# A change to a kernel

A Trainium2 kernel in raw Bass. Each change is traced through the code before it is run; then its result is given, and at the end why.

## The inputs

From the reference program:

~~~python
D_MODEL = 1024
BATCH = 1
SEQ = 512
DEPTH = 2
N_EVEN = (DEPTH + 1) // 2
N_ODD = DEPTH // 2
GLA_HEADS = 4
GLA_DK = 64
GLA_DV = 128
GLA_GATE_RANK = 16
GLA_GATE_TAU = 16.0
GLA_CHUNK = 64
DSA_HEADS = 4
DSA_HEAD_DIM = 128
IDX_HEADS = 8
IDX_DIM = 64
DSA_TOPK = 256
POOL_WINDOWS = (2, 4, 8, 16)
POOL_GROUPS = 4
POOL_CH = 128
SB_HEADS = 4
SB_HEAD_DIM = 128
BLOCK_Q = 128
ROPE_THETA = 10000.0
NORM_EPS = 1e-6
D_FF = ((8 * D_MODEL + 3 * 256 - 1) // (3 * 256)) * 256
AB_SPLITS = (GLA_HEADS * GLA_DK, GLA_HEADS * GLA_DK, GLA_HEADS * GLA_DV, GLA_GATE_RANK,
             GLA_HEADS * GLA_DV,
             DSA_HEADS * DSA_HEAD_DIM, DSA_HEADS * DSA_HEAD_DIM, DSA_HEADS * DSA_HEAD_DIM,
             IDX_HEADS * IDX_DIM, IDX_DIM, IDX_HEADS)
AB_IN = sum(AB_SPLITS)
D_MIX_AB = GLA_HEADS * GLA_DV + DSA_HEADS * DSA_HEAD_DIM
CD_SPLITS = (POOL_GROUPS * POOL_CH, SB_HEADS * SB_HEAD_DIM, SB_HEADS * SB_HEAD_DIM,
             SB_HEADS * SB_HEAD_DIM)
def setup_inputs(seed=0):
    out = dict(first_inputs(seed))
    for name, value in second_inputs(seed + 1).items():
        if name != "x":
            out[name + "_2"] = value
    return out
def setup_inputs(seed=0):
    import zlib
    import numpy as np
    out = dict(_drawn_inputs(seed))
    spreads = {}
    factors = {'gla_gate_b': 8.0,
     'gla_out_norm': 2.89,
     'dsa_q_norm': 8.0,
     'dsa_k_norm': 8.0,
     'sb_q_norm': 6.277,
     'sb_k_norm': 6.545,
     'diff_lambda_2': 6.458,
     'diff_subln_w_2': 7.854,
     'norm2_w_2': 3.494,
     'final_norm_w_2': 2.838}
    for name, (base, spread) in spreads.items():
        noise = np.random.default_rng([zlib.crc32(name.encode()), seed]).standard_normal(out[name].shape)
        drawn = base * np.exp(spread * noise) if base else spread * noise
        out[name] = __import__('jax').numpy.asarray(drawn.astype(out[name].dtype))
    for name, factor in factors.items():
        out[name] = (out[name] * factor).astype(out[name].dtype)
    return out
~~~

## The kernel

This version passes the check below. Parts that the changes do not touch are left out, as marked.

~~~python
import numpy as np
from contextlib import ExitStack
import concourse.bass as bass
from concourse import mybir
F32 = mybir.dt.float32
F32R = mybir.dt.float32r
I32 = mybir.dt.int32
ALU = mybir.AluOpType
ACT = mybir.ActivationFunctionType
AX = mybir.AxisListType.X
P = 128
D = 1024
KC = D // P
S = 512
NT = S // P
META = 16
SM = S + META
UNIT = 1024
# ... lines 19 to 25 left out
GH, GDK, GDV, GRANK, GCH = 4, 64, 128, 16, 64
NCH = S // GCH
DH = 4
IH, IDIM = 8, 64
TOPK = 128
RH, RDV = 4, 256
FH, FHD = 8, 64
# ... lines 33 to 36 left out
NEG = -1.0e30
# ... lines 38 to 40 left out
def _lay(table, *items):
    at = 0
    for name, width in items:
        table[name] = (at, at + width)
        at += width
    return at
NC_A = _lay(_C, ("ident", P), ("swap128", P), ("swap64", P), ("tri_bias", P), ("gla_mask", P),
            ("after", P), ("strict", P), ("chunk_carry", S), ("invf", 2), ("sign", 2), ("pool_rc", 64))
_E = {}
NC_B = _lay(_E, ("decay", RH * SM), ("dist", SM))
_V = {}
NV = _lay(_V, ("mix_norm", 2 * KC), ("ffn_norm", 2 * KC), ("ada_b", 2 * 48), ("c", KC), ("gate_b", 2),
          ("gla_out", 1), ("dsa_q", 1), ("dsa_k", 1), ("pool_scale", 4), ("sb_q", 1), ("sb_k", 1),
          ("norm1", KC), ("conv", 3 * KC), ("subln", 1), ("norm2", KC), ("final", KC), ("lam", 4))
ADA_UNITS = 4
ADA_FIRST = 2 * D // S
ADA_REST = 6
ADA_LATE = FF // 2 - 1
# ... lines 59 to 67 stand in the diff
LATE_TILES = [*(("qk", t) for t in (0, 4, 1, 5, 2, 6, 3, 7)), *(("gr", t) for t in range(4))]
QK_TILES = [t for name, t in LATE_TILES if name == "qk"]
ATT_AT, GO_AT, GO_SUM_AT = (9, 13, 17, 20), (11, 15, 19, 23), (12, 16, 20, 24)
KV_AT = (3, 5)
REST_SUM_AT = (9, 13, 17, 21)
STEPS = [(i, hd) for hd in range(DH) for i in range(NT)]
# ... lines 74 to 79 left out
def build(nc, A, plan):
    ctx = ExitStack()
    with ctx:
# ... lines 83 to 85 left out
        def sem(name):
            if name not in sems:
                sems[name] = ctx.enter_context(nc.semaphore(name))
            return sems[name]
# ... lines 90 to 93 left out
        full = [sem(f"full{b}") for b in range(8)]
        drained = [sem(f"drained{b}") for b in range(8)]
# ... lines 96 to 109 left out
        small = sb("small", [P, 64])
        sq = sb("sq", [P, 2, S])
        rs = sb("rs", [P, 2, S])
# ... lines 113 to 117 left out
        ps = ctx.enter_context(nc.psum_tensor("ps", [P, 8, S], F32))
# ... lines 119 to 123 left out
        h2_hi = f32r("h2_hi", hbuf_at, KC, SM)
        h2_lo = f32r("h2_lo", big_at, KC, SM)
        uppers = f32r("uppers", big_at + 4 * KC * SM, RING, UNIT)
        lowers = f32r("lowers", ring_at, RING, UNIT)
        AFTER_UPPERS = KC * SM + RING * UNIT
# ... lines 129 to 141 left out
        def C(name):
            return consts[:, _C[name][0]:_C[name][1]]
        def V(name, i=0, n=1):
            a = _V[name][0] + i
            return vecs[:, a:a + n]
        def area(start, *items):
            out, at = {}, start
# ... lines 149 to 159 left out
        eps_col, one_col = small[:, 0:1], small[:, 1:2]
        neg_lam, subln_s, sbq_s = small[:, 2:3], small[:, 3:4], small[:, 4:5]
# ... lines 162 to 186 left out
        L1, at1 = area(AFTER_UPPERS, ("qk", 8, S), ("sv", NT, S), ("u", 4, SM), ("s", 2, SM),
# ... lines 188 to 190 left out
        B1, _ = area(at1, ("L", 4, S), ("nl", 4, S), ("lb", 4, S), ("w", 4, S))
        RET, atd = area(AFTER_UPPERS, ("rg", 8, S), ("rq", 4, S), ("rk", 4, SM), ("dq", 8, S), ("dk", 8, SM),
                        ("rv", NT, D), ("rvm", D), ("dist", SM))
        R2, _ = area(atd, ("decay", RH, SM), ("sT", 2, S))
        merged = area(atd, ("merged", KC, S))[0]["merged"]
        rg_at = big_at + 4 * AFTER_UPPERS
        dq_at = rg_at + 4 * (8 * S + 4 * S + 4 * SM)
        ret_lo = f32r("ret_lo", rg_at, 8, S)
        rq_hi = f32r("rq_hi", rg_at + 4 * 8 * S, 4, S)
        rk_hi = f32r("rk_hi", rg_at + 4 * 12 * S, 4, SM)
        cv_hi = f32r("cv_hi", rg_at, 8, S)
        cv_lo = f32r("cv_lo", rg_at + 4 * 8 * S, 8, S)
        cv = big[:, AFTER_UPPERS + 8 * S:AFTER_UPPERS + 16 * S].rearrange("p (a b) -> p a b", b=S)
        od_hi = f32r("od_hi", dq_at, 8, S)
        od_lo = f32r("od_lo", dq_at + 4 * 8 * S, 8, SM)
        def ret_hi(k):
            return rq_hi[:, k // 2, :] if k % 2 == 0 else rk_hi[:, k // 2, 0:S]
        DF = {"dq": RET["dq"], "dk": RET["dk"], "dv": RET["rv"], "dvm": RET["rvm"]}
        flat = xres.rearrange("p a b -> p (a b)")
        F2 = {"L": flat[:, 0:4 * SM].rearrange("p (a b c) -> p a b c", b=2, c=SM),
# ... lines 211 to 216 stand in the diff
        last_tile = {}
        shift_uses = {"f0": 1, "n1": 2, "f1": 3}
        full_count = {}
        by_unit = {}
        def ready(eng, name, i=None):
            b, k = uses[name]
            if name in by_unit:
                read, n, step = by_unit[name]
                eng.wait_ge(read, n if i is None else i * step + n)
            else:
                eng.wait_ge(full[b], full_count[name])
            return b
        def was_drained(eng, name, i=None):
            b, k = uses[name]
            eng.wait_ge(drained[b], k + 1 if i is None else i + (k + 1))
        def x_chunk(eng, st, k):
            b, use = uses[(st, "y", k % 4)]
            eng.wait_ge(drained[b], use + k // 4 + 1)
# ... lines 235 to 237 left out
        nuse = [0] * 8
        nfull = [0] * 8
        @block.tensor
        def _(pe):
            def claim(b, name, unit_ends=False):
                if nuse[b]:
                    pe.wait_ge(drained[b], nuse[b])
                uses[name] = (b, nuse[b])
                nuse[b] += 1
                if not unit_ends:
                    nfull[b] += 1
                    full_count[name] = nfull[b]
# ... lines 250 to 261 left out
            def products(out, s, k, hi, lo, start, stop):
                upper, lower = uppers[:, s, k * P:(k + 1) * P], lowers[:, s, k * P:(k + 1) * P]
                pe.matmul(out, upper, hi, start=start, stop=False)
                pe.matmul(out, upper, lo, start=False, stop=False)
                return pe.matmul(out, lower, hi, start=False, stop=stop)
# ... lines 267 to 270 left out
            def h2_halves(k):
                return h2_hi[:, k, META:SM], h2_lo[:, k, META:SM]
            def fm_tile(name, b, rhs, st=None, halfway=None):
                claim(b, name, True)
                s = unit()
                with_unit(name)
                for k in range(KC):
                    if halfway is not None and k == KC // 2:
                        halfway()
                    if st is not None:
                        normed(st, k)
                    mm = products(ps[:, b, :], s, k, *rhs(k), k == 0, k == KC - 1)
                mm.then_inc(emptied[s], 1)
            def square_sum(st):
# ... lines 285 to 288 left out
                pe.matmul(ps[:, 6, :], ones[:, :], sq[:, 1, :], start=False, stop=True).then_inc(full[6], 1)
            def raw_tile(st, n, b, s, raw, shifted):
                if shifted:
# ... lines 292 to 297 left out
                    for k in range(KC):
                        for w in (uppers, lowers):
                            pe.matmul(ps[:, bank, 2 * (n % 2):2 * (n % 2) + 2], w[:, s, k * P:(k + 1) * P], shift_halves[:, k, :],
                                      start=k == 0 and w is uppers, stop=k == KC - 1 and w is lowers,
                                      skip_group_check=True)
# ... lines 303 to 317 left out
            def wide_tile(name, b, st=None):
# ... lines 319 to 322 left out
                for k in range(KC):
                    if st is not None:
                        normed(st, k)
                    for n in range(2):
                        at = slice(n * SM // 2, (n + 1) * SM // 2)
# ... lines 328 to 330 left out
            def tm_group(name, off, meta=None, first=4, between=None):
                for j in range(4):
# ... lines 333 to 335 left out
                    for kk in range(2):
# ... lines 337 to 340 left out
                        hi, lo = (h2_hi[:, k, :], h2_lo[:, k, :]) if off else (x_hi[:, k, :], x_lo[:, k, :])
# ... lines 342 to 352 left out
            def column_sum(name, b, src, sem_in, count, n=S):
                claim(b, name)
                pe.wait_ge(sem_in, count)
                pe.matmul(ps[:, b, 0:n], ones[:, :], src, start=True, stop=True).then_inc(full[b], 1)
# ... lines 357 to 407 left out
            for g in range(ADA_FIRST - 1):
                pe.wait_ge(sem("first_made"), g + 1)
                for c in range(NT):
                    at = (KC + g) * NT + c
# ... lines 412 to 520 left out
            for k in range(KC):
                normed("n0", k)
                rows = slice(k * P, k * P + GRANK + IH)
# ... lines 524 to 687 left out
            for g in range(4):
# ... lines 689 to 691 left out
                pe.matmul(ps[:, 7 - g % 2, :], poolw[:, g, :], L1["pooled"][:, g % 2, :],
                          start=True, stop=True).then_inc(full[7 - g % 2], 1)
            def sb_scores(hd):
                for j in reversed(range(NT)):
# ... lines 696 to 698 left out
                    pe.matmul(ps[:, j, 0:S - j * P], L1["qk"][:, 4 + hd, j * P:(j + 1) * P],
                              L1["qk"][:, hd, j * P:S], start=True, stop=True).then_inc(full[j], 1)
            sb_scores(0)
            for hd in range(DH):
                for n, j in enumerate(reversed(range(NT))):
# ... lines 704 to 707 left out
                    for jj in range(j + 1, NT):
                        mm = pe.matmul(ps[:, 4 + n % 2, (jj - j) * P:S - j * P], ones[:, :],
                                       B1["nl"][:, jj, 0:S - jj * P], start=False, stop=True,
                                       skip_group_check=True)
                    mm.then_inc(full[4 + n % 2], 1)
# ... lines 713 to 716 left out
                for j in range(NT):
                    mm = pe.matmul(ps[:, 6 + hd % 2, j * P:S], L1["sv"][:, j, hd * P:(hd + 1) * P],
                                   B1["w"][:, j, 0:S - j * P], start=j == 0, stop=True,
                                   skip_group_check=True)
                mm.then_inc(full[6 + hd % 2], 1)
# ... lines 722 to 737 left out
                    fm_tile(("dq", t), 2 + t % 2, h2_halves)
                else:
                    wide_tile(("dk", t - 8), 2)
            def ret_scores(n):
# ... lines 742 to 745 left out
                pe.matmul(ps[0:kp, n % 2, 0:S - q0], RET["rk"][:, hd, k0:k0 + kp], RET["rq"][:, hd, q0:S],
                          start=True, stop=True).then_inc(full[n % 2], 1)
            def ret_mean(hd):
# ... lines 749 to 752 left out
                mm.then_inc(full[6], 1)
            def ret_var(hd):
# ... lines 755 to 758 left out
                mm.then_inc(full[7], 1)
            for hd in range(RH):
                for j in range(-1, NT):
# ... lines 762 to 774 left out
                    was_drained(pe, ("rs", hd, j))
                    for v in range(2):
                        c = hd * RDV + v * P
                        vt = RET["rvm"][0:META, c:c + P] if j < 0 else RET["rv"][:, j, c:c + P]
                        mm = pe.matmul(ps[:, 4 + v, q0:S], vt, R2["sT"][0:kp, n % 2, 0:S - q0],
                                       start=j < 0, stop=True, skip_group_check=True)
                        if j == NT - 1:
                            mm.then_inc(full[4 + v], 1)
                        elif v == 1:
                            mm.then_inc(sem("ret_used"), 1)
            tm_group(("fv", 0), META, meta=4, first=0,
                     between=lambda m: {2: ret_mean, 4: ret_var}[m](RH - 1) if m in (2, 4) else None)
# ... lines 787 to 799 stand in the diff
                        mm.then_inc(emptied[s], 1)
            branch("br0", lambda k: (ret_hi(k), ret_lo[:, k, :]), "br0", lambda: pe.wait_ge(sem("ret_out"), 8))
            claim(7, "lam")
# ... lines 803 to 813 stand in the diff
                    q = DF["dq"][r:r + FHD, hd, i * P:(i + 1) * P]
                    mm = pe.matmul(ps[:, m, 0:(i + 1) * P], q, DF["dk"][r:r + FHD, hd, META:META + (i + 1) * P],
                                   start=True, stop=True)
                mm.then_inc(full[0], 1)
                claim(2, ("fsm", n))
# ... lines 819 to 837 stand in the diff
                    claim(6, ("fo", hd))
                was_drained(pe, ("fptm", n))
                o = ps[:, 6, i * P:(i + 1) * P]
                pe.matmul(o, DF["dvm"][0:META, hd * P:(hd + 1) * P], F2["PTm"][0:META, n % 2, :],
                          start=True, stop=True, skip_group_check=True)
                for j in range(i + 1):
                    mm = pe.matmul(o, DF["dv"][:, j, hd * P:(hd + 1) * P], F2["PT"][:, n % 2, j * P:(j + 1) * P],
                                   start=False, stop=True, skip_group_check=True)
                if i == NT - 1:
                    mm.then_inc(full[6], 1)
                else:
                    mm.then_inc(sem("diff_pv"), 1)
# ... lines 850 to 890 stand in the diff
                stream("up2", half * HALF2, HALF2)
                slot = ring_loop(HALF2 // 4, 4)
                take = bank_loop(HALF2 // 4, range(4), [(st, "up", q) for q in range(4)])
                if half == 0:
                    for q in range(4):
                        take(0, q)
                        raw_tile("f2", q, q, slot(0, q), x_halves, False)
                with pe.Fori(1 - half, HALF2 // 4) as i:
                    for q in range(4):
                        take(i, q)
                        s = slot(i, q)
                        for k in range(KC):
                            mm = products(ps[:, q, :], s, k, x_hi[:, k, :], x_lo[:, k, :], k == 0, k == KC - 1)
                        mm.then_inc(emptied[s], 1)
                stream("down2", half * KC * 2, KC * 2)
                slot = ring_loop(2, 8)
                hidden = {HALF2 - 4 + b: (drained[b], nuse[b]) for b in range(4)}
# ... lines 908 to 941 left out
        def _(act):
            chain = [0]
            def link(ins):
                chain[0] += 1
                ins.then_inc(sem("act_chain"), 1)
                act.wait_ge(sem("act_chain"), chain[0])
            def f(out, in_, func, **kw):
                return act.activation(out, in_, func, **kw)
            def drain(ins, b):
                return ins.then_inc(drained[b], 1)
            def drain_link(ins, name):
                drain(ins, uses[name][0])
                was_drained(act, name)
# ... lines 955 to 961 left out
            f(cond[:, :], V("c", 0, KC), ACT.Silu).then_inc(sem("cond_ready"), 1)
            def tables():
                act.preload_act_table_set("natural_log_exp_and_others")
            def rstd(out, name, count, done):
                b = ready(act, name)
                drain_link(f(out, ps[:, b, 0:out.shape[-1]], ACT.Ln, scale=1.0 / count, bias=eps_col), name)
                f(out, out, ACT.Exp, scale=-0.5).then_inc(done, 1)
            def square(st, y, k):
# ... lines 970 to 974 left out
                f(sq[:, k % 2, :], xres[:, k, :], ACT.Square).then_inc(sem("x_squared"), 1)
            def scale(st, k, weight):
# ... lines 977 to 981 left out
                f(ps[:, TEMP[k % 2], :], xres[:, k, :], ACT.Copy, scale=weight[:, k:k + 1]).then_inc(sem("x_scaled"), 1)
# ... lines 983 to 1124 left out
                  accum_out=L0["stat"][:, n % 2, 1:2]).then_inc(sem("dsa_exp"), 1)
# ... lines 1126 to 1194 left out
            for t in range(4):
                act.wait_ge(sem("u_scaled"), t + 1)
                b = uses[("u", t)][0]
                drain(f(L1["u"][:, t, META:SM], ps[:, b, :], ACT.Identity, bias=first_bias[:, t:t + 1]), b)
            def sqk_rstd(t):
                if t >= 2:
                    act.wait_ge(sem("sqk_normed"), t - 1)
                rstd(rs[:, t % 2, :], ("sqk_ss", t), P, sem("sqk_rs"))
            for t in range(8):
                b = ready(act, ("sqk", t))
                drain_link(f(L1["qk"][:, t, :], ps[:, b, :], ACT.Copy), ("sqk", t))
                if t >= 2:
                    ready(act, ("sqk_ss", t - 2))
                f(sq[:, t % 2, :], L1["qk"][:, t, :], ACT.Square).then_inc(sem("sqk_squared"), 1)
# ... lines 1209 to 1211 left out
            for g in range(4):
                b = ready(act, ("py", g))
                drain(f(L1["mix"][:, g, :], ps[:, b, :], ACT.Copy, scale=V("pool_scale", g)), b)
            def sb_log(hd):
                for j in reversed(range(NT)):
# ... lines 1217 to 1222 left out
                    f(B1["L"][:, j, 0:w], B1["L"][:, j, 0:w], ACT.Ln, bias=one_col).then_inc(sem("sb_ln"), 1)
            sb_log(0)
            for hd in range(DH):
                for n, j in enumerate(reversed(range(NT))):
# ... lines 1227 to 1230 left out
                    f(B1["w"][:, j, 0:w], B1["lb"][:, j, 0:w], ACT.Exp).then_inc(sem("sb_e"), 1)
# ... lines 1232 to 1234 left out
                drain(f(L1["mix"][:, 4 + hd, :], ps[:, b, :], ACT.Copy), b)
# ... lines 1236 to 1240 left out
            f(sq[:, 0, 0:KC * META], metaT[:, :, :].rearrange("p a b -> p (a b)"), ACT.Square).then_inc(sem("meta_squared"), 1)
            ffn("f1")
            tables()
            rstd(meta_rs, "meta_ss", D, sem("meta_root"))
# ... lines 1245 to 1250 left out
            act.dma_start(RET["dist"], A["tables2"][:, RH * SM:NC_B]).then_inc(sem("tables2_loaded"), 16)
            def wide(dst, name, scale=1.0):
                for n in range(2):
                    b = ready(act, (name, n))
                    drain(f(dst[:, n * SM // 2:(n + 1) * SM // 2], ps[:, b, 0:SM // 2], ACT.Copy, scale=scale), b)
            for t in range(4):
                wide(RET["rk"][:, t, :], ("rk", t), HEAD_SCALE)
            for t in range(8):
                b = ready(act, ("rg", t))
                drain(f(RET["rg"][:, t, :], ps[:, b, :], ACT.Silu), b)
            tables()
            def half_tokens(name, g, dst):
                for i in range(NT // 2, NT):
                    b = ready(act, ((name, g), i))
                    drain(f(dst[:, i, g * S:(g + 1) * S], ps[:, b, :], ACT.Copy), b)
            def ret_squares(hd):
                for v in range(2):
# ... lines 1268 to 1271 left out
                    f(sq[:, v, :], gate[:, v, :], ACT.Square).then_inc(sem("ret_sq"), 1)
            def ret_root(hd):
                rstd(rs[:, hd % 2, :], ("rvar", hd), RDV, sem("ret_rs"))
            for g in range(2):
                half_tokens("rv", g, RET["rv"])
            for hd in range(RH):
                for n in range(NT):
# ... lines 1279 to 1285 stand in the diff
                        (ret_squares, ret_root)[n](hd - 1)
                for v in range(2):
                    b = ready(act, ("ro", hd, v))
                    if hd:
                        act.wait_ge(sem("ret_out"), 2 * hd)
                    drain(f(gate[:, v, :], ps[:, b, :], ACT.Copy), b)
            ret_squares(RH - 1)
            ret_root(RH - 1)
            for g in range(2):
                half_tokens("fv", g, DF["dv"])
            def branch(st):
                with act.Fori(0, KC // 2) as i:
                    for p in range(2):
                        g, u = (st, "b", 2 * p), (st, "b", 2 * p + 1)
                        b = ready(act, g, i)
                        act.wait_ge(drained[uses[u][0]], i + uses[u][1])
                        drain(f(gate[:, p, :], ps[:, b, :], ACT.Sigmoid), b)
            act.wait_ge(sem("ret_out"), 8)
            branch("br0")
            b = ready(act, "lam")
            tables()
            drain(f(lam_e, ps[:, b, 0:2], ACT.Exp), b)
            def diff_exp(n):
# ... lines 1309 to 1315 stand in the diff
                w = (n % NT + 1) * P
                if n >= 2:
                    if (n - 2) % NT == NT - 1:
                        ready(act, ("fo", (n - 2) // NT))
                    else:
                        act.wait_ge(sem("diff_pv"), (NT - 1) * ((n - 2) // NT) + (n - 2) % NT + 1)
                b = ready(act, ("fpt", n))
                drain(f(F2["PT"][:, n % 2, 0:w], ps[:, b, 0:w], ACT.Copy), b)
                b = ready(act, ("fptm", n))
                drain(f(F2["PTm"][0:META, n % 2, :], ps[0:META, b, 0:P], ACT.Copy), b)
            def diff_square(hd):
                b = ready(act, ("fo", hd))
                if hd >= 2:
                    ready(act, ("fo_ss", hd - 2))
# ... lines 1330 to 1339 stand in the diff
                if name == "cc":
                    if t >= 2:
# ... lines 1342 to 1361 stand in the diff
            tables()
            for k in range(KC):
                square("f2", "m2", k)
                scale("f2", k, V("norm2", 0, KC))
            b = ready(act, ("f2", "ss"))
            drain_link(f(tail_rs, ps[:, b, :], ACT.Ln, scale=1.0 / D, bias=eps_col), ("f2", "ss"))
            f(tail_rs, tail_rs, ACT.Exp, scale=-1.0).then_inc(sem("x_root"), 2)
            for half in range(2):
                st = f"f2{half}"
                with act.Fori(0, HALF2 // 4) as i:
                    for q in range(4):
                        b2, use = uses[(st, "up", (q + 2) % 4)]
                        act.wait_ge(drained[b2], i + (use + (1 if q >= 2 else 0)))
# ... lines 1375 to 1378 left out
            rstd(rs[:, 0, :], ("nf", "ss"), D, sem("final_root"))
        @block.gpsimd
        def _(pool):
            def split_unit(u, i=0):
# ... lines 1383 to 1385 left out
                pool.tensor_tensor(uppers[:, s, :], w, ones[:, 0:1].broadcast_to((P, UNIT)), ALU.mult)\
# ... lines 1387 to 1399 left out
        def _(dve):
            chain = [0]
            def link(ins):
                chain[0] += 1
                ins.then_inc(sem("dve_chain"), 1)
                dve.wait_ge(sem("dve_chain"), chain[0])
            def drain(ins, b):
                return ins.then_inc(drained[b], 1)
            def drain_link(ins, name):
                drain(ins, uses[name][0])
                was_drained(dve, name)
            tt, stt, ts = dve.tensor_tensor, dve.scalar_tensor_tensor, dve.tensor_scalar
# ... lines 1412 to 1419 left out
            tt(lamp[:, 1:2], V("lam", 2)[0:FHD], V("lam", 3)[0:FHD], ALU.mult).then_inc(sem("lam_prod"), 1)
            dve.memset(small[:, 12:13], 0.0).then_inc(sem("small_ready"), 1)
# ... lines 1422 to 1426 left out
            def split(v, st, k):
                link(dve.tensor_copy(x_hi[:, k, :], v))
                tt(x_lo[:, k, :], v, x_hi[:, k, :].bitcast(F32), ALU.subtract).then_inc(sem(st + "_split"), 1)
            def make_coef(weight, layer, part, halves=True):
# ... lines 1431 to 1434 left out
                hi, lo = shift_halves[:, :, 0], shift_halves[:, :, 1]
                link(dve.tensor_copy(hi, shift))
                tt(lo, shift, hi.bitcast(F32), ALU.subtract).then_inc(sem("shift_split"), 1)
                dve.memset(small[:, 10:11], 0.0).then_inc(sem("coef_ready"), 1)
            def raw_split(st, k, hi, lo):
# ... lines 1440 to 1442 left out
                tt(lo, t, hi.bitcast(F32), ALU.subtract).then_inc(sem("x_raw"), 1)
# ... lines 1444 to 1557 left out
            def first_pass(st, late):
                layer = 0 if st == "f0" else 1
                shift = M(layer, 3, 0, KC)
                def pair(p):
# ... lines 1562 to 1575 left out
                    hi, lo = hid[:, 0, p, :], hid[:, 1, p, :]
# ... lines 1577 to 1595 left out
            def ffn_pass(st, i, late):
                for p in range(2):
# ... lines 1598 to 1600 left out
                    if type(i) is int:
                        at = slice(i * 2 + p, i * 2 + p + 1)
                    else:
                        at = bass.ds(i * 2 + p, 1)
                    hi, lo = hid[:, 0, at, :], hid[:, 1, at, :]
# ... lines 1606 to 1755 left out
                        ins = dve.tensor_copy(G["st"][:, p, 1, :], kv)
# ... lines 1757 to 1780 left out
            def mix_split(k):
                hi, lo = mix_halves(k)
# ... lines 1783 to 1792 left out
                dve.tensor_reduce(L0["stat"][:, n % 2, 0:1], T["P"][:, n % 2, 0:w], AX, ALU.max, negate=True)\
# ... lines 1794 to 1861 left out
            for g, win in enumerate(WINDOWS):
                was_drained(dve, ("u", g))
                u = L1["u"][:, g, :]
                src, width, w = u, 1, 0
                while width < win:
                    dst = L1["s"][:, w, :]
                    link(tt(dst[:, META:SM], src[:, META:SM], src[:, META - width:SM - width], ALU.add))
                    src, width, w = dst, 2 * width, 1 - w
# ... lines 1870 to 1911 left out
            tt(h2_lo[:, :, 0:META], meta_h, h2_hi[:, :, 0:META].bitcast(F32), ALU.subtract).then_inc(sem("meta_split"), 1)
            dve.memset(small[:, 10:11], 0.0).then_inc(sem("coef_ready"), 1)
            residual("f1", "n2", 1, 5, raw=lambda k: (late_hi[:, k, :], late_lo[:, k, :]), held=last_tile["f1"])
            for g in range(2):
                for k in range(4 * g, 4 * g + 4):
                    normalise("n2", k, h2_hi[:, k, META:SM], h2_lo[:, k, META:SM], V("norm1", 0, KC))
                for t in range(2 * g, 2 * g + 2):
# ... lines 1919 to 1921 left out
                    drain(tt(RET["rq"][:, t, :], ps[:, b, :], tail_rs, ALU.mult), b)
# ... lines 1923 to 1931 left out
            def ret_centre(hd):
                b = ready(dve, ("rmu", hd))
                was_drained(dve, ("ro", hd, 1))
                for v in range(2):
                    ins = stt(gate[:, v, :], ps[:, b, :], -1.0 / RDV, gate[:, v, :], ALU.mult, ALU.add)
                    ins.then_inc(drained[b] if v else sem("ret_yc"), 1)
            def ret_norm(hd):
                dve.wait_ge(sem("ret_rs"), hd + 1)
                for v in range(2):
                    link(tt(gate[:, v, :], gate[:, v, :], rs[:, hd % 2, :], ALU.mult))
                    r, hi = RET["rg"][:, 2 * hd + v, :], ret_hi(2 * hd + v)
                    link(tt(r, r, gate[:, v, :], ALU.mult))
                    link(dve.tensor_copy(hi, r))
                    tt(ret_lo[:, 2 * hd + v, :], r, hi.bitcast(F32), ALU.subtract).then_inc(sem("ret_out"), 1)
            for hd in range(RH):
                for j in range(-1, NT):
                    n = 5 * hd + j + 1
                    w, c0, kp = (S, META, META) if j < 0 else (S - j * P, 0, P)
# ... lines 1950 to 1957 left out
                    drain(tt(R2["sT"][0:kp, n % 2, 0:w], ps[0:kp, b, 0:w], R2["decay"][0:kp, hd, c0:c0 + w], ALU.mult),
# ... lines 1959 to 1963 left out
            def branch(st, first, last=False):
                with dve.Fori(0, KC // 2) as i:
                    for p in range(2):
                        m = merged[:, bass.ds(i * 2 + p, 1), :]
                        was_drained(dve, (st, "b", 2 * p), i)
                        b = ready(dve, (st, "b", 2 * p + 1), i)
                        g, y = gate[:, p:p + 1, :], ps[:, b:b + 1, :]
                        if first:
                            drain(tt(m, g, y, ALU.mult), b)
                        else:
                            tt(sq[:, p:p + 1, :], g, y, ALU.mult).then_inc(sem(st + "_gated"), 1)
                            dve.wait_ge(sem(st + "_gated"), i * 2 + p + 1)
                            drain(tt(m, m, sq[:, p:p + 1, :], ALU.add), b)
                        if last:
                            hi, lo = od_hi[:, bass.ds(i * 2 + p, 1), :], od_lo[:, bass.ds(i * 2 + p, 1), 0:S]
                            was_drained(dve, (st, "b", 2 * p + 1), i)
                            dve.tensor_copy(hi, m).then_inc(sem("m2_upper"), 1)
                            dve.wait_ge(sem("m2_upper"), i * 2 + p + 1)
                            tt(lo, m, hi.bitcast(F32), ALU.subtract).then_inc(sem("m2_split"), 1)
            token_major("fv", DF["dv"], DF["dvm"])
            branch("br0", True)
            was_drained(dve, "lam")
            link(stt(neg_lam, small[:, 7:8], -LAM_INIT, small[:, 6:7], ALU.add, ALU.subtract))
            dve.wait_ge(sem("x_spilled"), 16)
            def diff_front(n):
                hd, i = n // NT, n % NT
                w = (i + 1) * P
                slope = float(2.0 ** (-8.0 / FH * (hd + 1.0)))
# ... lines 1992 to 2022 stand in the diff
                u = CV_U[:, t % 2, :]
                cvt = cv[:, t, :]
                if name == "cx":
                    was_drained(dve, ("cc", t, half))
                    b = ready(dve, (name, t, half))
# ... lines 2028 to 2052 stand in the diff
            dve.memset(small[:, 10:11], 0.0).then_inc(sem("coef_ready"), 1)
            residual("m2", "f2", raw=x_both)
            for half in range(2):
                st = f"f2{half}"
                with dve.Fori(0, HALF2 // 4) as i:
                    for q in range(4):
                        hi, lo = (hid2[:, part, bass.ds(i * 4 + q, 1), :] for part in range(2))
                        n = i * 4 + (half * HALF2 + q + 1)
                        b = uses[(st, "up", q)][0]
# ... lines 2062 to 2065 left out
                        dve.tensor_copy(hi, u).then_inc(sem("f2_upper_half"), 1)
                        dve.wait_ge(sem("f2_upper_half"), n)
                        drain(tt(lo, u, hi.bitcast(F32), ALU.subtract), b)
                if half == 0:
                    dve.wait_ge(sem("x_root"), 2 * NORMS["f2"] + 2)
                residual(st, "nf" if half else None, rs2=True)
            dve.wait_ge(sem("final_root"), 1)
            for k in range(KC):
                stt(hbuf[:, k, 0:S], xres[:, k, :], V("final", k), rs[:, 0, :], ALU.mult, ALU.mult)\
# ... lines 2075 to 2091 left out
def _consts():
# ... lines 2093 to 2095 left out
    same = (r // GCH) == (c // GCH)
# ... lines 2097 to 2107 left out
    dist = np.where(d >= 0, -d, -1.0e34)
    return np.ascontiguousarray(a), np.concatenate([*decay, dist], 1).astype(np.float32)
def kernel(**a):
# ... lines 2111 to 2126 left out
    conv = np.stack([_fm(w2, 7168, 8192), _fm(w2, 8192, 9216), _fm(w2, 6144, 7168)], 1).reshape(-1, P, UNIT)
# ... lines 2128 to 2175 left out
~~~

## The check

Each version is built for the chip and then run in the instruction-level simulator with its race detector on. The run must end, and the outputs must be finite and agree with the reference within bounds. A version can fail by a data race, a semaphore race, a deadlock, NaN or inf, wrong values, a read of memory that it has not written, or a refusal by the build. The simulator fills memory that was never written with NaN and refuses most reads of bytes that still belong to an earlier tile.

## Change 1, to the kernel above

~~~diff
--- before.py
+++ after.py
@@ -59,9 +59,9 @@
 ADA_LAST = DEPTH * 6 * D // S - ADA_FIRST - ADA_REST - ADA_LATE
 assert ADA_LAST == NT
 CONV_PIECES = [(t, what) for t in range(KC) for what in (("cc", 0), ("cc", 1), ("cx", 0), ("cx", 1), ("cb", None))]
+DIFF_STEPS = FH * NT + 3
 def conv_pieces(n):
-    steps = FH * NT
-    return CONV_PIECES[len(CONV_PIECES) * n // steps:len(CONV_PIECES) * (n + 1) // steps]
+    return CONV_PIECES[len(CONV_PIECES) * n // DIFF_STEPS:len(CONV_PIECES) * (n + 1) // DIFF_STEPS]
 TURN_ORDER = [12, *range(8, 12), *range(8)]
 REL_FIRST = 2
 REL_ENDS = REL_FIRST + (NT - 1) * IH // 2
@@ -211,6 +211,7 @@
               "PTm": flat[:, 4 * SM:4 * SM + 2 * P].rearrange("p (a b) -> p a b", b=P),
               "stat": flat[:, 4 * SM + 2 * P:4 * SM + 2 * P + 16].rearrange("p (a b) -> p a b", b=8),
               "PT": gate}
+        DIAG = flat[:, 6 * SM + 2 * P + 16:6 * SM + 6 * P + 16].rearrange("p (a b c) -> p a b c", b=2, c=P)
         CV_U = flat[:, 4 * SM + 2 * P + 16:6 * SM + 2 * P + 16].rearrange("p (a b) -> p a b", b=SM)
         spill = nc.dram_tensor("spill", (P, KC, S), F32).ap()
         uses = {}
@@ -787,13 +788,14 @@
             tm_group(("fv", 1), META, meta=3)
             def branch(st, src, uname, src_done):
                 stream(uname, 0, 2 * KC)
-                src_done()
                 slot = ring_loop(KC // 2, 4)
                 take = bank_loop(KC // 2, range(4), [(st, "b", q) for q in range(4)])
                 with pe.Fori(0, KC // 2) as i:
                     for q in range(4):
                         take(i, q)
                         s = slot(i, q)
+                        if q % 2:
+                            src_done()
                         for k in range(KC):
                             hi, lo = src(k) if q % 2 else h2_halves(k)
                             mm = products(ps[:, q, :], s, k, hi, lo, k == 0, k == KC - 1)
@@ -803,11 +805,14 @@
             pe.wait_ge(sem("lam_prod"), 1)
             pe.matmul(ps[:, 7, 0:2], ones[0:FHD, :], lamp[0:FHD, :], start=True, stop=True).then_inc(full[7], 1)
             fsteps = [(hd, i) for hd in range(FH) for i in range(NT)]
+            conv_bank = [0]
+            def next_conv_bank():
+                conv_bank[0] += 1
+                return (7, 3)[conv_bank[0] % 2]
             def diff_scores(n):
                 hd, i = fsteps[n]
                 if n == 0:
-                    for b in (1, 3):
-                        pe.wait_ge(drained[b], nuse[b])
+                    pe.wait_ge(drained[1], nuse[1])
                 claim(0, ("fs", n))
                 for m in range(2):
                     r = m * FHD
@@ -819,19 +824,23 @@
                 for m in range(2):
                     r = m * FHD
                     q = DF["dq"][r:r + FHD, hd, i * P:(i + 1) * P]
-                    mm = pe.matmul(ps[:, 2 + m, 0:META], q, DF["dk"][r:r + FHD, hd, 0:META],
-                                   start=True, stop=True)
+                    mm = pe.matmul(ps[:, 2, m * META:(m + 1) * META], q, DF["dk"][r:r + FHD, hd, 0:META],
+                                   start=True, stop=True, skip_group_check=True)
                 mm.then_inc(full[2], 1)
             def diff_transposes(n):
                 hd, i = fsteps[n]
                 claim(4, ("fpt", n))
                 claim(5, ("fptm", n))
-                pe.wait_ge(sem("diff_probs"), n + 1)
-                src = F2["L"][:, n % 2, 0, :]
+                pe.wait_ge(sem("diff_diag"), n + 1)
                 for j in range(i + 1):
-                    mm = pe.transpose(ps[:, 4, j * P:(j + 1) * P], src[:, META + j * P:META + (j + 1) * P], C("ident"))
+                    for m in range(2):
+                        mm = pe.matmul(ps[:, 4, j * P:(j + 1) * P], F2["L"][:, n % 2, m, META + j * P:META + (j + 1) * P],
+                                       DIAG[:, n % 2, m, :], start=m == 0, stop=m == 1)
                 mm.then_inc(full[4], 1)
-                pe.transpose(ps[0:META, 5, 0:P], src[:, 0:META], C("ident")).then_inc(full[5], 1)
+                for m in range(2):
+                    mm = pe.matmul(ps[0:META, 5, 0:P], F2["L"][:, n % 2, m, 0:META], DIAG[:, n % 2, m, :],
+                                   start=m == 0, stop=m == 1)
+                mm.then_inc(full[5], 1)
             def diff_outputs(n):
                 hd, i = fsteps[n]
                 if i == 0:
@@ -850,41 +859,42 @@
             conv_slot = {}
             def conv_piece(t, what):
                 name, half = what
+                b = next_conv_bank()
                 if half is None:
-                    fm_tile(("cb", t), 7, h2_halves)
+                    fm_tile(("cb", t), b, h2_halves)
                     return
-                claim(7, (name, t, half), half == 1)
+                claim(b, (name, t, half), half == 1)
                 if half == 0:
                     conv_slot[name] = unit()
                 s = conv_slot[name]
                 for k in range(KC):
                     at = slice(half * SM // 2, (half + 1) * SM // 2)
-                    mm = products(ps[:, 7, 0:SM // 2], s, k, h2_hi[:, k, at], h2_lo[:, k, at], k == 0, k == KC - 1)
+                    mm = products(ps[:, b, 0:SM // 2], s, k, h2_hi[:, k, at], h2_lo[:, k, at], k == 0, k == KC - 1)
                 if half == 0:
-                    mm.then_inc(full[7], 1)
+                    mm.then_inc(full[b], 1)
                 else:
                     with_unit((name, t, half))
                     mm.then_inc(emptied[s], 1)
             stream("in2", 48, 24)
-            diff_scores(0)
-            for n in range(len(fsteps) + 1):
+            for n in range(DIFF_STEPS):
                 pieces = conv_pieces(n)
-                if n:
-                    diff_transposes(n - 1)
+                for piece in pieces[:1]:
+                    conv_piece(*piece)
+                if n == 0:
+                    diff_scores(0)
+                hd, i = (n - 3) // NT, (n - 3) % NT
+                if i == NT - 1 and hd >= 0:
+                    column_sum(("fo_ss", hd), next_conv_bank(), sq[:, hd % 2, :], sem("fo_squared"), hd + 1)
                 if n + 1 < len(fsteps):
                     diff_scores(n + 1)
-                for piece in pieces[:-1]:
+                for piece in pieces[1:]:
                     conv_piece(*piece)
-                for piece in pieces[-1:]:
-                    conv_piece(*piece)
-                if n:
-                    diff_outputs(n - 1)
-                    hd, i = fsteps[n - 1]
-                    if i == 0 and hd:
-                        column_sum(("fo_ss", hd - 1), 5, sq[:, (hd - 1) % 2, :], sem("fo_squared"), hd)
-            column_sum(("fo_ss", FH - 1), 5, sq[:, (FH - 1) % 2, :], sem("fo_squared"), FH)
-            branch("br1", lambda k: (od_hi[:, k, :], od_lo[:, k, 0:S]), "br1", lambda: pe.wait_ge(sem("diff_out"), FH))
-            branch("br2", lambda k: (cv_hi[:, k, :], cv_lo[:, k, :]), "br2", lambda: pe.wait_ge(sem("conv_out"), KC))
+                if 1 <= n <= len(fsteps):
+                    diff_transposes(n - 1)
+                if 2 <= n <= len(fsteps) + 1:
+                    diff_outputs(n - 2)
+            branch("br1", lambda k: (od_hi[:, k, :], od_lo[:, k, 0:S]), "br1", lambda: was_drained(pe, ("fo_ss", FH - 1)))
+            branch("br2", lambda k: (cv_hi[:, k, :], cv_lo[:, k, :]), "br2", lambda: was_drained(pe, ("cb", KC - 1)))
             mix_out("m2", "w_out2", lambda k: (od_hi[:, k, :], od_lo[:, k, 0:S]))
             for half in range(2):
                 st = f"f2{half}"
@@ -1279,7 +1289,7 @@
                     t = NT * hd + n
                     if t < 8:
                         b = ready(act, ("dq", t))
-                        drain(f(DF["dq"][:, t, :], ps[:, b, :], ACT.Copy, scale=FHD ** -0.5), b)
+                        drain(f(DF["dq"][:, t, :], ps[:, b, :], ACT.Copy, scale=FHD ** -0.5 * 2.0 ** (8.0 / FH * (t + 1))), b)
                     else:
                         wide(DF["dk"][:, t - 8, :], ("dk", t - 8))
                     if hd and n < 2:
@@ -1309,7 +1319,7 @@
                 w = META + (n % NT + 1) * P
                 act.wait_ge(sem("diff_max"), n + 1)
                 for m in range(2):
-                    ins = f(F2["L"][:, n % 2, m, 0:w], F2["L"][:, n % 2, m, 0:w], ACT.Exp,
+                    ins = f(F2["L"][:, n % 2, m, 0:w], F2["L"][:, n % 2, m, 0:w], ACT.Exp, scale=-1.0,
                             bias=F2["stat"][:, n % 2, m:m + 1], accum_out=F2["stat"][:, n % 2, 2 + m:3 + m])
                 ins.then_inc(sem("diff_exp"), 1)
             def diff_pt(n):
@@ -1330,10 +1340,17 @@
                 o = DF["dk"][:, hd, 0:S]
                 drain_link(f(o, ps[:, b, :], ACT.Copy), ("fo", hd))
                 f(sq[:, hd % 2, :], o, ACT.Square).then_inc(sem("fo_squared"), 1)
-            def diff_rstd(hd):
+            def diff_root(hd):
                 if hd >= 2:
-                    act.wait_ge(sem("diff_out"), hd - 1)
-                rstd(rs[:, hd % 2, :], ("fo_ss", hd), P, sem("fo_rs"))
+                    was_drained(act, ("fo_ss", hd - 2))
+                b = ready(act, ("fo_ss", hd))
+                link(f(rs[:, hd % 2, :], ps[:, b, :], ACT.Ln, scale=1.0 / P, bias=eps_col))
+                f(ps[:, b, :], rs[:, hd % 2, :], ACT.Exp, scale=-0.5).then_inc(sem("fo_rs"), 1)
+            def diff_diag(n):
+                st = F2["stat"][:, n % 2, :]
+                act.wait_ge(sem("diff_sums"), n + 1)
+                f(DIAG[:, n % 2, 0, :], C("ident"), ACT.Copy, scale=st[:, 4:5])
+                f(DIAG[:, n % 2, 1, :], C("ident"), ACT.Copy, scale=st[:, 6:7]).then_inc(sem("diff_diag"), 1)
             NF = FH * NT
             def conv_copy(t, what):
                 name, half = what
@@ -1342,20 +1359,26 @@
                         was_drained(act, ("cb", t - 2))
                     b = ready(act, (name, t, half))
                     drain(f(CV_U[:, t % 2, half * SM // 2:(half + 1) * SM // 2], ps[:, b, 0:SM // 2], ACT.Copy), b)
-            for n in range(NF + 1):
+                elif name == "cb":
+                    was_drained(act, ("cx", t, 1))
+                    f(cv[:, t, :], CV_U[:, t % 2, META - 2:SM - 2], ACT.Copy, scale=V("conv", t)).then_inc(sem("conv_tap"), 1)
+            for n in range(DIFF_STEPS):
+                if 1 <= n <= NF:
+                    diff_diag(n - 1)
                 if n < NF:
                     diff_exp(n)
-                if n:
-                    for piece in conv_pieces(n - 1):
-                        conv_copy(*piece)
+                for piece in conv_pieces(n):
+                    conv_copy(*piece)
+                hd, i = (n - 3) // NT, (n - 3) % NT
+                if i == NT - 1 and hd >= 0:
+                    diff_root(hd)
+                if 1 <= n <= NF:
                     diff_pt(n - 1)
-                    hd, i = (n - 1) // NT, (n - 1) % NT
-                    if i == NT - 1:
-                        diff_square(hd)
-                    if i == 0 and hd:
-                        diff_rstd(hd - 1)
-            diff_rstd(FH - 1)
-            act.wait_ge(sem("diff_out"), FH)
+                hd, i = (n - 2) // NT, (n - 2) % NT
+                if i == NT - 1 and 0 <= hd < FH:
+                    diff_square(hd)
+            was_drained(act, ("fo_ss", FH - 1))
+            was_drained(act, ("cb", KC - 1))
             act.dma_start(xres[:, :, :], spill).then_inc(sem("x_back"), 16)
             branch("br1")
             branch("br2")
@@ -1992,31 +2015,29 @@
                 if n >= 2:
                     ready(dve, ("fptm", n - 2))
                 ready(dve, ("fs", n))
-                L = F2["L"][:, n % 2, :, :]
+                ready(dve, ("fsm", n))
+                L, st = F2["L"][:, n % 2, :, :], F2["stat"][:, n % 2, :]
                 c0 = SM - w - META
-                dist = RET["dist"].unsqueeze(1)
-                drain(stt(L[:, :, META:META + w], dist[:, :, c0 + META:SM].broadcast_to((P, 2, w)), slope,
-                          ps[:, 0:2, 0:w], ALU.mult, ALU.add), 0)
-                ready(dve, ("fsm", n))
-                drain_link(stt(L[:, :, 0:META], dist[:, :, c0:c0 + META].broadcast_to((P, 2, META)), slope,
-                               ps[:, 2:4, 0:META], ALU.mult, ALU.add),
-                           ("fsm", n))
-                dve.tensor_reduce(F2["stat"][:, n % 2, 0:2], L[:, :, 0:META + w], AX, ALU.max, negate=True)\
-                    .then_inc(sem("diff_max"), 1)
+                for m in range(2):
+                    ins = dve.tensor_tensor_reduce(L[:, m, 0:META], ps[:, 2, m * META:(m + 1) * META], RET["dist"][:, c0:c0 + META],
+                                                   -slope, -NEG, ALU.add, ALU.min, st[:, m:m + 1])
+                drain_link(ins, ("fsm", n))
+                for m in range(2):
+                    ins = dve.tensor_tensor_reduce(L[:, m, META:META + w], ps[:, m, 0:w], RET["dist"][:, c0 + META:SM],
+                                                   -slope, st[:, m:m + 1], ALU.add, ALU.min, st[:, m:m + 1])
+                drain_link(ins, ("fs", n))
+                dve.memset(small[:, 11:12], 0.0).then_inc(sem("diff_max"), 1)
             def diff_back(n):
-                w = META + (n % NT + 1) * P
-                L, st = F2["L"][:, n % 2, :, 0:w], F2["stat"][:, n % 2, :]
+                st = F2["stat"][:, n % 2, :]
                 dve.wait_ge(sem("diff_exp"), n + 1)
                 link(dve.reciprocal(st[:, 4:6], st[:, 2:4]))
-                ts(st[:, 6:7], st[:, 5:6], neg_lam, None, ALU.mult)
-                link(ts(L[:, 0, :], L[:, 0, :], st[:, 4:5], None, ALU.mult))
-                stt(L[:, 0, :], L[:, 1, :], st[:, 6:7], L[:, 0, :], ALU.mult, ALU.add).then_inc(sem("diff_probs"), 1)
+                ts(st[:, 6:7], st[:, 5:6], neg_lam, None, ALU.mult).then_inc(sem("diff_sums"), 1)
             def diff_norm(hd):
                 dve.wait_ge(sem("fo_rs"), hd + 1)
-                o, hi = DF["dk"][:, hd, 0:S], od_hi[:, hd, :]
-                link(stt(o, o, subln_s, rs[:, hd % 2, :], ALU.mult, ALU.mult))
-                link(dve.tensor_copy(hi, o))
-                tt(od_lo[:, hd, 0:S], o, hi.bitcast(F32), ALU.subtract).then_inc(sem("diff_out"), 1)
+                o, hi, h = DF["dk"][:, hd, 0:S], od_hi[:, hd, :], ps[:, uses[("fo_ss", hd)][0], :]
+                link(stt(h, o, subln_s, h, ALU.mult, ALU.mult))
+                link(dve.tensor_copy(hi, h))
+                drain(tt(od_lo[:, hd, 0:S], h, hi.bitcast(F32), ALU.subtract), uses[("fo_ss", hd)][0])
             NF = FH * NT
             def conv_part(t, what):
                 name, half = what
@@ -2028,25 +2049,24 @@
                     uh = u[:, half * SM // 2:(half + 1) * SM // 2]
                     drain_link(tt(uh, uh, ps[:, b, 0:SM // 2], ALU.mult), (name, t, half))
                 elif name == "cb":
-                    link(ts(cvt, u[:, META - 2:SM - 2], V("conv", t), None, ALU.mult))
+                    dve.wait_ge(sem("conv_tap"), t + 1)
                     link(stt(cvt, u[:, META - 1:SM - 1], V("conv", KC + t), cvt, ALU.mult, ALU.add))
                     link(stt(cvt, u[:, META:SM], V("conv", 2 * KC + t), cvt, ALU.mult, ALU.add))
                     b = ready(dve, ("cb", t))
-                    drain_link(tt(cvt, cvt, ps[:, b, :], ALU.mult), ("cb", t))
-                    link(dve.tensor_copy(cv_hi[:, t, :], cvt))
-                    tt(cv_lo[:, t, :], cvt, cv_hi[:, t, :].bitcast(F32), ALU.subtract).then_inc(sem("conv_out"), 1)
-            for n in range(NF + 1):
+                    y, hi = ps[:, b, :], cv_hi[:, t, :]
+                    link(tt(y, cvt, y, ALU.mult))
+                    link(dve.tensor_copy(hi, y))
+                    drain(tt(cv_lo[:, t, :], y, hi.bitcast(F32), ALU.subtract), b)
+            for n in range(DIFF_STEPS):
+                if 1 <= n <= NF:
+                    diff_back(n - 1)
                 if n < NF:
                     diff_front(n)
-                if n:
-                    diff_back(n - 1)
-                if n:
-                    for piece in conv_pieces(n - 1):
-                        conv_part(*piece)
-                    hd, i = (n - 1) // NT, (n - 1) % NT
-                    if i == 1 and hd:
-                        diff_norm(hd - 1)
-            diff_norm(FH - 1)
+                for piece in conv_pieces(n):
+                    conv_part(*piece)
+                hd, i = (n - 3) // NT, (n - 3) % NT
+                if i == NT - 1 and hd >= 0:
+                    diff_norm(hd)
             branch("br1", False)
             branch("br2", False, last=True)
             dve.wait_ge(sem("x_back"), 16)
~~~

### Trace

1. The hunks in order.
   - `DIFF_STEPS = FH * NT + 3` = 35 replaces 32 in `conv_pieces`; 40 pieces are spread over 35 steps.
   - `DIAG` is a new view of `flat` (xres), 4·P words after `CV_U`.
   - `branch` on PE moves `src_done()` inside the `Fori`, under `q % 2`.
   - Conv banks alternate between 7 and 3 through `next_conv_bank`, and the initial wait on bank 3 is dropped.
   - The `fsm` scores move from banks 2 and 3 into bank 2, columns 0:16 and 16:32.
   - `diff_transposes` becomes matmuls against `DIAG`.
   - The PE step loop is reordered, with outputs two steps behind.
   - ACT: dq scale, Exp with scale -1, `diff_root`, `diff_diag`, the conv tap, and a new loop.
   - DVE: `tensor_tensor_reduce`, `diff_back`, `diff_norm`, `conv_part`, and a new loop.

2. Space for `DIAG`. It starts at 6·528+256+16 = 3440 and ends at 3168+768+16 = 3952. The shape "(a b c)" with b=2, c=128 gives a=2, 512 words. `flat` has 8·512 = 4096 words, so it fits. `CV_U` runs from 2112+272 = 2384 to 3440, with no overlap. xres is spilled first: DVE waits `x_spilled` before its loop, and `DIAG` is first written after `diff_sums`≥1, which comes after that wait. It closes there.

3. Conv banks. `next_conv_bank` is called only on PE; the other engines read `uses`. 40 pieces and 8 sums use banks 7 and 3. `claim` waits `drained[b]` ≥ nuse[b]. Bank 7 was last used by "lam" and bank 3 by `br0`; each is claimed before writing, so the dropped wait on bank 3 is covered by `claim`. Bank 1 is still waited on for `fs`. Units: `cc`/`cx` half 0 does not pass unit_ends, so full[b] is incremented and `full_count` recorded. Half 1 goes through `with_unit` and `emptied`. `fm_tile` on bank 3 works the same way.

4. Drain counts. `drained[b]` must rise once per use. `cc`: ACT's `drain`. `cx`: DVE's `drain_link`. `cb`: the last `tt` drains. `fo_ss`: `diff_root` uses `link`, and `diff_norm` drains once. `fs`: `drain_link(ins, ("fs", n))` on bank 0. `fsm`: bank 2. Each is one increment, so the counts agree. `claim` makes successive drains of one bank ordered, even across ACT and DVE.

5. PE order at step n: first piece, (scores 0), `fo_ss`, scores n+1, remaining pieces, transposes n-1, outputs n-2. Does scores(n+1) wait on something later? `claim(0)` needs drain of `fs` n, which is `diff_front(n)` on DVE. DVE at step n does back(n-1), front(n), then pieces. back(n-1) needs exp(n-1), which ACT issues at step n-1. front(n) needs `fptm` n-2, transposed by PE at step n-1. This is satisfied before PE step n ends.
   PE's first piece at step n claims a bank whose last use was two claims ago, drained by DVE/ACT in step n-2 or n-1. Two pieces per step at most (40/35), plus one sum.

6. A step where two pieces and a sum coincide on PE: piece a, sum, scores, piece b. Piece b claims the bank of piece a, which waits for its drain by ACT or DVE at the same step n. For `cb` this is DVE after front(n) and back(n-1). front(n) needs scores n, already issued at step n-1; back(n-1) needs exp(n-1). ACT at step n: diag(n-1), exp(n) (needs front(n)), pieces, root. ACT copies `cc` after exp(n). None needs PE work after piece b, so it proceeds. DVE's `cx` needs `("cc", t, half)`, drained by ACT earlier in order. When pieces are `cb` then `cc` of the next t, ACT's tap needs `cx` drained, earlier in list order. `cc` at t waits `cb` t-2, long past.
   If the sum's bank equals the bank of the preceding step's last piece, that piece drains at step n-1, before DVE's later work; no cycle appears. The sum waits `fo_squared` = hd+1 for step n=4hd+6: ACT's `diff_square(hd)` runs at its step n-2=4hd+3, n=4hd+5, one step earlier, and needs `fo` from PE outputs at that same step. Satisfied.

7. ACT `diff_pt(n-1)` at step n needs `fpt` n-1, issued by PE at step n after scores n+1. PE's scores n+1 need front(n) on DVE, and transposes need `diff_diag` n, issued at ACT step n's start. `claim(4)` needs the drain of `fpt` n-2, done at ACT step n-1. diff_pt(n-1) waits `diff_pv` for n-3: PE outputs n-3 at PE step n-1. Good. The `DIAG` slot: diag(n-1) writes slot (n-1)%2, read by transposes n-3 at PE step n-2. Does ACT hold an ordering? ACT ran diff_pt(n-3) at step n-2, with `ready(fptm)` after the last matmul. Closed.
   `L` slot: front(n) overwrites L[n%2], read by transposes n-2; `ready(dve, ("fptm", n - 2))` closes it, and PE completes in order. stat[n%2] columns 4 and 6: read by `diff_diag(n-2)`, which precedes transposes n-2. back(n) rewrites them after exp(n). Closed.

8. dq scale. It is FHD^-0.5 · 2^(8/FH·(t+1)) = scale·1/slope for head t, since slope = 2^(-(hd+1)). ps holds s/slope, dist is -d. `tensor_tensor_reduce` receives (ps, dist, -slope, init, add, min): (ps+dist)·(-slope) = -(s - slope·d), reduced by min, giving -max. Exp with scale -1 and bias stat = -max yields exp(logit - max). Masked entries: dist = -1.0e34; times -slope this is at most 0.5e34, positive and finite; exp(-huge) = 0. Initial value -NEG = 1e30, above real values. Slopes are powers of two, so the scaling is exact. Fully masked meta columns do not occur, as meta is always at a lower position. The second pass seeds from the first by `st[:, m:m + 1]`.

9. That seed is a `[P,1]` value read by the second reduce after being written by the first. Between them is `drain_link(ins, ("fsm", n))`, where ins is the m=1 reduce. For m=0, the reduce is issued earlier with no increment of its own. Does waiting on m=1's completion cover m=0's? VectorE is strict FIFO, and per the Trainium skill's VectorE page the next op does not start until the 8-stage pipe empties; that page also says one intervening DVE op removes staleness. The same pattern, an increment on the second of a pair, is used by ACT's `diff_exp`. The m=0 second reduce writes its own seed cell in place: one instruction, scalar read on load, accumulator out at the end. `diff_max` is then a memset after `drain_link` on fs, so completion is awaited. Operand legality: one PSUM input and one SBUF input each, fp32; in range. `ready(fs)` covers banks 0 and 1 through the m=1 matmul's increment.

10. `diff_back`: link on reciprocal, then `ts` on stat 6, increment `diff_sums`. ACT reads 4 and 6 afterwards. `diff_diag`'s second activation carries the increment; strict FIFO covers the first. The matmul L.T @ DIAG gives L[q,k]·w[q] transposed; two terms sum with start on m=0 per column block. Closing j's pair before the next start is safe, although start clears the bank's bits. For fsm, two start matmuls at disjoint columns only clear bits, not data.

11. `diff_root` writes Exp into ps bank b while holding `fo_ss`; the bank is undrained, so PE cannot claim it. The Ln link orders read then write. DVE waits `fo_rs`, then `stt(h, o, subln_s, h)` with only one PSUM tensor. fp32 write to PSUM is legal. `rs[hd%2]` reuse waits `fo_ss` hd-2 drained. sq[hd%2] is rewritten by `diff_square(hd)`, which readies `fo_ss` hd-2. `cb`: y in PSUM, likewise one PSUM input.

12. Waits on `was_drained(("fo_ss", hd))` assume `uses` entries exist on ACT/DVE at trace time; PE's block is traced first. In PE's `branch`, `was_drained` inside the `Fori` is a repeated constant wait, monotone. The drains of `("fo_ss", 7)` and `("cb", 7)` on DVE follow all previous diff_norms, in FIFO. Last sum: hd=7 at n=34, last step; last `cb` piece also n=34.

13. Does the `branch` claim pass the counts? 48 calls are made, starting at bank 3. `conv_pieces(34)` is pieces 38 and 39, so calls 46, 47, 48 are piece 38 on bank 7, `fo_ss` 7 on bank 3 and `("cb", 7)` on bank 7. Bank 3 is taken by `br1` at q=3, after the q=1 wait for its drain, and bank 7 is not a branch bank. The constant waits stay true on trips two to four.

14. Does moving `src_done()` let a gate tile overwrite live data? The q=0 tile uses `h2_halves` and bank 0, protected by `take`. ACT's `branch("br1")` writes `gate`, which is PT, only after `was_drained(act, ("fo_ss", FH - 1))`; that sum needs fo 7, hence all reads of PT. The DMA into xres follows both new waits: cb 7 covers the CV_U reads, and fo 7 covers PTm, L and DIAG.

15. Overlays. `od_hi` lies on dq and `od_lo` on dk. diff_norm(hd) writes only head hd, after that head's outputs, so its scores are over. It reads o into PSUM under `link` before writing `od_lo` on the same bytes. `cv` and `cv_lo` are the same bytes; `link(tt(y, cvt, y, ...))` precedes the `cv_lo` write. ACT's tap writes `cv[:, t]` on the former rq/rk (ret_hi) bytes. Those were last read by PE in `br0`, and ACT already waited on "lam", a later matmul in PE's order. The tap reads CV_U after `was_drained(act, ("cx", t, 1))`, and DVE updates cvt only after `conv_tap`. CV_U reuse waits for `cb` t-2, which drains after all its reads.

16. Removed semaphores `diff_probs`, `diff_out` and `conv_out` have their printed waits replaced. Any use in left-out lines cannot be seen. The Trainium skill does not say how the reduce form's scale and seed act; the printed dq factor agrees with (a+b)·scale.

17. Weighing. No certain fault appears. The riskiest new access is the reduce seed `st[:, m:m + 1]`, closed by `drain_link(ins, ("fsm", n))`; next is the held `fo_ss` bank, closed by the single drain in `diff_norm`. The residual risk is the new instruction's exact rules and schedule corners. The forecast is that the version passes.

Verdict before the run: it passes the check (chance of passing: 77 in 100).

### Result

The version failed with a data race.

~~~text
PsumBankConflict: PSUM bank conflict (core 0): PE WRITE(ps) and the earlier PE WRITE(ps) both use PSUM bank 2, partitions 0-31, and nothing orders them: the earlier instruction is PE instruction #7350 and engine PE is only synchronized with PE instructions through #7322. PSUM collision: two Tensor Engine matmuls from different row tiles (stationary operands at SBUF partitions 0 and 64, tiling mode 64x128) write the same PSUM bank quadrant (partitions 0-127 and 0-127) without ordering. The PE array runs different row tiles of one tiling mode concurrently; on trn2 this is NRT error 1004 (PSUM_COLLISION) at 4 or more fp32 columns per matmul and silently wrong sums at 1-2 columns.
Prior Instruction I-5990 :  PE Matmult wait:S[drained2]>=70 out=[dt.float32@ps_set+1024:[[4096, 128], [1, 16]]] in=[dt.float32@big_set+20672:[[34816, 64], [1, 16]], dt.float32@big_set+16576:[[34816, 64], [1, 128]]] start_tensor_calc=True stop_tensor_calc=True tile_size=(64, 128) tile_position=(0, 0) 
Current Instruction I-5991 :  PE Matmult out=[dt.float32@ps_set+1040:[[4096, 128], [1, 16]]] in=[dt.float32@big_set+2248896:[[34816, 64], [1, 16]], dt.float32@big_set+2244800:[[34816, 64], [1, 128]]] start_tensor_calc=True stop_tensor_calc=True tile_size=(64, 128) tile_position=(64, 0)  update:S[full2]++1
~~~

## Trying a fix

The message names two PE writes to PSUM bank 2: prior I-5990 writes 16 columns at ps_set+1024 with tile_position (0, 0), and current I-5991 writes 16 columns at ps_set+1040 with tile_position (64, 0). Bank 2 begins at word 2 * 512 = 1024. They are the two META products of `diff_scores`, whose operands start at partition r = m * FHD, 0 or 64. The change moved m = 1 from bank 3 into `ps[:, 2, m * META:(m + 1) * META]`. `claim(2, ("fsm", n))` orders only the pair against earlier users. Disjoint columns and queue order do not separate row tiles. The repair needs completion of m = 0 before m = 1. Every bank already has a role here, so a semaphore keeps the new layout. The `fs` pair uses separate banks, and the `DIAG` products use all 128 rows.

~~~diff
--- before.py
+++ after.py
@@ -825,7 +825,9 @@
                     r = m * FHD
                     q = DF["dq"][r:r + FHD, hd, i * P:(i + 1) * P]
+                    if m:
+                        pe.wait_ge(sem("fsm_first"), n + 1)
                     mm = pe.matmul(ps[:, 2, m * META:(m + 1) * META], q, DF["dk"][r:r + FHD, hd, 0:META],
                                    start=True, stop=True, skip_group_check=True)
-                mm.then_inc(full[2], 1)
+                    mm.then_inc(full[2] if m else sem("fsm_first"), 1)
             def diff_transposes(n):
                 hd, i = fsteps[n]
~~~

The m = 0 product raises `fsm_first` on completion, and PE waits for n + 1 before the other row tile writes bank 2. Each of the 32 calls adds one, so the count is exact and no other engine is involved. `full[2]` still rises once per step. The cost is one more semaphore. The main risk is a second fault behind the first, in the `tensor_tensor_reduce` calls or the reordered schedule. Chance of passing: 77 in 100.

The patched version passed the check.

The run confirms that ordering the m = 0 product before the m = 1 product in bank 2 removes the conflict, and that no second fault stood behind it in the check; the patched version was not run on a chip. The patch cures the fault. PE now waits for m = 0 to complete before it issues m = 1, which gives up the overlap of the two row tiles; the shared bank 2 and the rest of the change stay. The printed lines show no other place to mend.

## Why change 1 failed

The rule is on the PSUM page of the Trainium skill: different row tiles may not access one PSUM bank at the same time, and software must synchronise them. It covers 16 fp32 columns, so a chip is harmed too. Before the change, `ps[:, 2 + m, 0:META]` gave each row tile its own bank, so the two products could overlap safely. The wait added by the patch rests on an increment attached to the matmul itself, which fires on completion.

The trace in hindsight. Step 10 went wrong: "two start matmuls at disjoint columns only clear bits, not data." It treated the shared bank as a question of `has_written` alone. Step 1 had noted the move into bank 2, but no step looked at the operands' start partitions. The printed lines `r = m * FHD` and `DF["dq"][r:r + FHD, hd, ...]` and the deleted `2 + m` showed two row tiles losing their separate banks.

Step 7's "PE completes in order" does not close this, since queue order does not keep different row tiles out of one bank at the same time.

In step 9 the intervening-op remark was unneeded: the wait in `drain_link` follows the m=1 reduce on a strict FIFO queue. Its statement that the next op does not start until the pipe empties is too broad, because the VectorE page adds that a next op that is not held starts earlier. Step 9's "The m=0 second reduce writes its own seed cell in place" also stands in the patched version, which passed.

Step 3 says `cc`/`cx` half 0 "does not pass unit_ends"; it passes `half == 1`, which is False, so the count is right.

To carry over. When matmul outputs are merged into one PSUM bank, compare the SBUF start partitions of their operands: different row tiles of one tiling mode, such as matmuls with K of 64 at partitions 0 and 64, that write the same PSUM bank quadrant need a completion wait or an explicit drain between them, or separate banks, even with disjoint columns.
